# A change to a kernel

A Trainium2 kernel in raw Bass. Each change is traced through the code before it is run; then its result is given, and at the end why.

## The inputs

From the reference program:

~~~python
D_MODEL = 2048
BATCH = 1
SEQ = 256
DEPTH = 2
N_MIXERS = 3
EPS = 1e-6
SB_HEADS = 16
SB_HEAD_DIM = D_MODEL // SB_HEADS
SB_BLOCK = 128
GM_WIDTH = D_MODEL
GM_GROUPS = 16
GM_GROUP_DIM = GM_WIDTH // GM_GROUPS
GM_CHUNK = 128
RET_HEADS = 8
RET_QK_DIM = D_MODEL // RET_HEADS
RET_V_DIM = 2 * D_MODEL // RET_HEADS
RET_CHUNK = 128
ROPE_BASE = 10000.0
D_FF = -(-8 * D_MODEL // (3 * 256)) * 256
kernel_name = "hybrid_sb_gmlp_retention_trunk"
_drawn_inputs = setup_inputs
def setup_inputs(seed: int = 0) -> dict:
    key = jax.random.key(seed)
    ks = jax.random.split(key, 20)
    D, f32 = D_MODEL, jnp.float32
    n_sb = len(range(0, DEPTH, N_MIXERS))
    n_gm = len(range(1, DEPTH, N_MIXERS))
    n_ret = len(range(2, DEPTH, N_MIXERS))
    def w(k, shape, fan_in):
        return jax.random.normal(k, shape, f32) * (fan_in ** -0.5)
    def gain(k, shape):
        return 1.0 + 0.02 * jax.random.normal(k, shape, f32)
    return {
        "x": jax.random.normal(ks[0], (BATCH, SEQ, D), f32),
        "sb_norm": gain(ks[1], (n_sb, D)),
        "sb_w_qkv": w(ks[2], (n_sb, D, 3 * D), D),
        "sb_w_o": w(ks[3], (n_sb, D, D), D),
        "gm_norm": gain(ks[4], (n_gm, D)),
        "gm_w_in": w(ks[5], (n_gm, D, 2 * GM_WIDTH), D),
        "gm_v_norm": gain(ks[6], (n_gm, GM_WIDTH)),
        "gm_w_s": w(ks[7], (n_gm, GM_GROUPS, GM_CHUNK, GM_CHUNK), GM_CHUNK),
        "gm_b_s": 1.0 + 0.1 * jax.random.normal(ks[8], (n_gm, GM_GROUPS, GM_CHUNK), f32),
        "gm_w_o": w(ks[9], (n_gm, GM_WIDTH, D), GM_WIDTH),
        "ret_norm": gain(ks[10], (n_ret, D)),
        "ret_w_qkvg": w(ks[11], (n_ret, D, 6 * D), D),
        "ret_gn": gain(ks[12], (n_ret, 2 * D)),
        "ret_w_o": w(ks[13], (n_ret, 2 * D, D), 2 * D),
        "ffn_norm": gain(ks[14], (DEPTH, D)),
        "ffn_w_gate_up": w(ks[15], (DEPTH, D, 2 * D_FF), D),
        "ffn_w_down": w(ks[16], (DEPTH, D_FF, D), D_FF),
        "final_norm": gain(ks[17], (D,)),
    }
def setup_inputs(seed=0):
    import zlib
    import numpy as np
    out = dict(_drawn_inputs(seed))
    spreads = {}
    factors = {'sb_norm': 3.363,
     'gm_norm': 4.231,
     'gm_v_norm': 24.365,
     'ffn_norm': 3.083,
     'final_norm': 7.972,
     'gm_b_s': 2.741}
    for name, (base, spread) in spreads.items():
        noise = np.random.default_rng([zlib.crc32(name.encode()), seed]).standard_normal(out[name].shape)
        drawn = base * np.exp(spread * noise) if base else spread * noise
        out[name] = __import__('jax').numpy.asarray(drawn.astype(out[name].dtype))
    for name, factor in factors.items():
        out[name] = (out[name] * factor).astype(out[name].dtype)
    return out
~~~

## The kernel

This version passes the check below. Parts that the changes do not touch are left out, as marked.

~~~python
import concourse.bass as bass
from concourse import mybir
from contextlib import ExitStack
def hybrid_trunk(nc, x, sb_norm, sb_w_qkv, sb_w_o, gm_norm, gm_w_in, gm_v_norm, gm_w_s, gm_b_s, gm_w_o,
                 ffn_norm, ffn_w_gate_up, ffn_w_down, final_norm, out):
    f32 = mybir.dt.float32
    f32r = mybir.dt.float32r
    bf16 = mybir.dt.bfloat16
    ALU = mybir.AluOpType
    ACT = mybir.ActivationFunctionType
    AX = mybir.AxisListType
    P = 128
    Q = 32
    S, D = x.shape
    RT = S // P
    F = ffn_w_down.shape[1]
    CH = 512
    KD = D // P
    KF = F // P
    ND = D // CH
    NF = F // CH
    TC = CH // P
    A = (D - CH) // 2
# ... lines 24 to 27 left out
    RING = 4
    LEAD = 3
    KP = 2
    PD = KD // KP
    PF = KF // KP
    assert PD % RING == 0 and 2 * PF % RING == 0
    AT_QKV = 0
    AT_SBO = AT_QKV + 3 * ND * PD
    AT_UP = [AT_SBO + ND * PD, 0]
    AT_DOWN = [AT_UP[0] + 2 * NF * PD, 0]
    AT_GMI = AT_DOWN[0] + ND * PF
    AT_GMO = AT_GMI + 2 * ND * PD
    AT_UP[1] = AT_GMO + ND * PD
# ... lines 41 to 46 stand in the diff
    ctx = ExitStack()
    with ctx:
        def sb(name, shape, dt=f32):
            return ctx.enter_context(nc.sbuf_tensor(name, shape, dt))
        def sem(name):
            return ctx.enter_context(nc.semaphore(name))
        h = sb("h", [P, RT, D])
        xT = sb("xT", [P, KD, 2, S], f32r)
        xT_hi, xT_lo = xT[:, :, 0], xT[:, :, 1]
        raw = sb("raw", [P, RING, KP, CH])
# ... lines 57 to 59 left out
        res = sb("res", [P, RT, CH])
# ... lines 61 to 65 left out
        rows = sb("rows", [4 * KD, P])
# ... lines 67 to 79 left out
        HB = KF * S * 4
# ... lines 81 to 85 left out
        FREE = KD * S * 4
        CB = RT * CH * 4
        q_s = at("q_s", FREE, [P, RT, CH])
# ... lines 89 to 101 left out
        vn = at("vn", HB + FREE, [P, RT, D])
# ... lines 103 to 107 left out
        tp = [ctx.enter_context(nc.psum_tensor(f"tp{i}", [P, TC * S], f32)) for i in range(2)]
        raw_loaded = [sem(f"raw_loaded{i}") for i in range(RING)]
        hi_ready, lo_ready, used = sem("hi_ready"), sem("lo_ready"), sem("used")
        consts_filled, consts_ready = sem("consts_filled"), sem("consts_ready")
        first_loaded, rows_loaded = sem("first_loaded"), sem("rows_loaded")
        rows_turned, cols_ready = sem("rows_turned"), sem("cols_ready")
        x_loaded = [sem(f"x_loaded{c}") for c in range(ND)]
        x0_rest_loaded, w0_half_loaded = sem("x0_rest_loaded"), sem("w0_half_loaded")
        half_hi, half_lo, warm_filled = sem("half_hi"), sem("half_lo"), sem("warm_filled")
        n_turned = [sem(f"n{m}_turned") for m in range(4)]
        n_hi = [sem(f"n{m}_hi") for m in range(4)]
        n_lo = [sem(f"n{m}_lo") for m in range(4)]
# ... lines 120 to 122 left out
        q_out, k_out, v_out = sem("q_out"), sem("k_out"), sem("v_out")
# ... lines 124 to 128 left out
        res_ready = [sem(f"res_ready{i}") for i in range(4)]
# ... lines 130 to 144 left out
        out_r0, out_act, out_dve, stored = sem("out_r0"), sem("out_act"), sem("out_dve"), sem("stored")
# ... lines 146 to 155 left out
        def _(sp):
            def load_x(cs, done):
                sp.dma_start(h[:, :, cs], x[:, cs].rearrange("(r p) n -> p r n", p=P)).then_inc(done, 16)
            def load(base, it, per, p, src, k0):
                if not (base == 0 and isinstance(it, int) and it == 0 and p < RING):
# ... lines 161 to 178 stand in the diff
                with sp.Fori(first, w.shape[1] // CH) as c:
                    for p in range(PD):
# ... lines 181 to 187 stand in the diff
                            load(AT_UP[layer], i, 2 * PD, sec * PD + p, src, p * KP)
                down = ffn_w_down[layer].rearrange("(k p) n -> p k n", p=P)
                with sp.Fori(0, ND // 2) as i:
                    for cc in range(2):
# ... lines 192 to 215 stand in the diff
        @block.gpsimd
        def _(pool):
            for t, v in ((ident[:, :], 0.0), (below[:, :], 1.0), (upto[:, :], 1.0), (stop[:, :], 1.0),
# ... lines 219 to 229 left out
            for m, src in enumerate((ffn_norm[0], gm_norm[0], ffn_norm[1])):
                nc.gpsimd.dma_start(rows[m * KD:(m + 1) * KD, :],
                                    src.rearrange("(k p) -> k p", p=P)).then_inc(rows_loaded, 16)
            nc.gpsimd.dma_start(rows[3 * KD:4 * KD, :], gm_b_s[0]).then_inc(rows_loaded, 16)
# ... lines 234 to 238 left out
            nc.gpsimd.dma_start(gain_bc[:, :], gm_v_norm[0:1, :].to_broadcast([P, D])).then_inc(vgain_loaded, 16)
            power(1)
            pool.wait_ge(used, AT_GMI)
# ... lines 242 to 245 left out
            nc.gpsimd.dma_start(gain_bc[:, :], final_norm[0:1, :].to_broadcast([P, D])).then_inc(fgain_loaded, 16)
# ... lines 247 to 252 left out
        def _(act):
            act.dma_start(rows_first[:, :], sb_norm[0].rearrange("(k p) -> k p", p=P)).then_inc(first_loaded, 16)
            def split(base, it, per, p):
                act.wait_ge(raw_loaded[p % RING], 16 * fills(base, it, per, p))
                if not (base == 0 and isinstance(it, int) and it == 0 and p < RING):
                    act.wait_ge(used, base + it * per + p - RING + 1)
                nc.scalar.activation(w_hi[:, p % RING], raw[:, p % RING], ACT.Copy).then_inc(hi_ready, 1)
            def ahead(base, it, per, p):
                if not (base == AT_DOWN[1] and isinstance(it, int) and base + it * per + p + LEAD >= PIECES):
                    split(base, it, per, p + LEAD)
            def turned_gained(m, c, seen):
                act.wait_ge(n_turned[m], seen)
                for k in range(TC):
                    last = nc.scalar.activation(tile(xT_hi, c * TC + k),
                                                tp[0 if m or half(c) == 0 else 1][:, k * S:(k + 1) * S], ACT.Copy,
                                                scale=cols[:, bass.ds(c * TC + (m * KD + k), 1)])
                last.then_inc(n_hi[m], 1)
            def x_tiles_gained(ks, seen):
                act.wait_ge(n_turned[0], seen)
                for k in ks:
                    nc.scalar.activation(tile(xT_hi, k), tp[half(k // TC)][:, (k % TC) * S:(k % TC + 1) * S], ACT.Copy,
                                         scale=cols[:, k:k + 1]).then_inc(n_hi[0], 1)
            def split_half(p, n, done):
                ks = slice(n * KP // 2, (n + 1) * KP // 2)
                nc.scalar.activation(w_hi[:, p, ks], raw[:, p, ks], ACT.Copy).then_inc(done, 1)
# ... lines 278 to 282 left out
            def carry(which, m, c):
                act.wait_ge(res_ready[which], c + 1)
                nc.scalar.activation(h[:, :, bass.ds(c * CH, CH)], res[:, :, :], ACT.Copy)
                squares(m, c, res)
            def norm_chunk(which, m, c):
                carry(which, m, c)
                turned_gained(m, c, c + 1)
            def q_or_k(j, sec, dst, done, t_end):
                act.wait_ge(used, AT_QKV + j * (3 * PD) + t_end)
                if not isinstance(j, int):
                    act.wait_ge(qk_turned, j * 2 - 1 + sec)
                for r in range(RT):
                    last = nc.scalar.activation(dst[:, r], acc_at(j * 3 + sec, r), ACT.Copy, scale=rstd[:, 0, r:r + 1])
                last.then_inc(done, 1)
            def qkT_copy(g, second):
                act.wait_ge(qk_turned, g * 2 + (1 + second))
                nc.scalar.activation((kT if second else qT)[:, :, :], (k_t if second else q_t)[:, :, :],
                                     ACT.Copy).then_inc(qkT_ready, 1)
            def v_scaled(j):
                act.wait_ge(used, AT_QKV + j * (3 * PD) + 3 * PD)
# ... lines 303 to 305 left out
            def sigmoids(g, i):
                act.wait_ge(z_ready, g * HG + (i + 1))
                nc.scalar.activation(keep[:, :], tp[0][:, 0:ZW], ACT.Sigmoid, scale=-SB_SCALE)
                nc.scalar.activation(take[:, :], tp[0][:, 0:ZW], ACT.Sigmoid, scale=SB_SCALE).then_inc(sig_ready, 1)
            def probT_copy(g, i):
                act.wait_ge(pT_turned, g * HG + (i + 1))
                nc.scalar.activation(probT[:, :], tp[0][:, CH:CH + ZW], ACT.Copy).then_inc(pT_ready, 1)
# ... lines 313 to 316 left out
            def attention(g, t):
                if t == 1:
                    qkT_copy(g, 0)
                if t == 3:
                    qkT_copy(g, 1)
                for i in range(HG):
                    if t == 5 + 4 * i:
                        sigmoids(g, i)
                for i in range(HG):
                    if t == 9 + 4 * i:
                        o_high(g, i)
                    if t == 7 + 4 * i:
                        probT_copy(g, i)
            act.wait_ge(w0_half_loaded, 16)
            split_half(0, 0, half_hi)
            act.wait_ge(rows_turned, 1)
            nc.scalar.activation(cols[:, 0:KD], tp[1][:, 0:KD], ACT.Copy).then_inc(cols_ready, 1)
            act.wait_ge(cols_ready, 1)
            x_tiles_gained((0, 1), 1)
            act.wait_ge(raw_loaded[0], 16)
            split_half(0, 1, hi_ready)
            x_tiles_gained((2, 3), 2)
            act.wait_ge(raw_loaded[1], 16)
            split_half(1, 0, half_hi)
            split_half(1, 1, hi_ready)
            x_tiles_gained((4, 5), 3)
            split(AT_QKV, 0, 3 * PD, 2)
# ... lines 344 to 366 stand in the diff
                        v_scaled(j)
                    if with_attention:
                        attention(j - 1, t)
            qkv_round(0, False)
            with act.Fori(1, ND) as j:
                qkv_round(j, True)
            g = ND - 1
            for s in range(2 * PD):
                ahead(AT_SBO, 0, 2 * PD, s)
# ... lines 376 to 386 left out
                if s == 2 * PD - 1:
                    norm_chunk(0, 1, 0)
            def residual_rest(which, m, base, first):
                with act.Fori(first, ND) as c:
                    for p in range(PD):
                        ahead(base, c, PD, p)
                        if p == 1:
                            carry(which, m, c - 1)
# ... lines 395 to 402 stand in the diff
                last.then_inc(gate_ready[layer], 1)
            def hidden_high(layer, i):
                act.wait_ge(f_turned[layer], i + 1)
                nc.scalar.activation(hid_hi[:, bass.ds(i * TC, TC), :],
                                     tp[1][:, :].rearrange("p (k t) -> p k t", k=TC), ACT.Copy).then_inc(f_hi[layer], 1)
            def ffn_up(layer):
                m = 1 + 2 * layer
# ... lines 410 to 419 stand in the diff
                        if t == PD - 1:
                            act.wait_ge(f_res[layer], i)
                            gate_silu(layer, i)
# ... lines 423 to 425 left out
            for it in range(ND // 2):
                for t in range(2 * PF):
                    ahead(AT_DOWN[0], it, 2 * PF, t)
                    if t == PD and it == 0:
                        hidden_high(0, NF - 1)
                    c = 2 * it + t // PF - 1
                    if t % PF == 1 and c >= 0:
# ... lines 433 to 440 stand in the diff
            def ws_evac(n):
# ... lines 442 to 458 stand in the diff
                        gelu(c, [vn[:, r, bass.ds(c * CH, CH)] for r in range(RT)])
            def y_high(c):
                act.wait_ge(y_turned, c + 1)
                nc.scalar.activation(hid_hi[:, bass.ds(c * TC, TC), :],
                                     tp[0][:, :].rearrange("p (k t) -> p k t", k=TC), ACT.Copy).then_inc(y_hi, 1)
            def u_chunk(c, carried):
                for p in range(PD):
                    ahead(AT_GMI + ND * PD, c, PD, p)
# ... lines 467 to 482 left out
            def final_squares(c):
                act.wait_ge(res_ready[3], c + 1)
# ... lines 485 to 487 left out
            for it in range(ND // 2):
                for t in range(2 * PF):
                    ahead(AT_DOWN[1], it, 2 * PF, t)
                    if t == PD and it == 0:
                        hidden_high(1, NF - 1)
# ... lines 493 to 495 left out
                        final_squares(1)
            for r in range(RT):
                act.wait_ge(res_ready[3], ND + r)
# ... lines 499 to 504 stand in the diff
                dve.wait_ge(hi_ready, base + it * per + p + 1)
                nc.vector.tensor_tensor(w_lo[:, p % RING], raw[:, p % RING], w_hi[:, p % RING].bitcast(f32),
                                        ALU.subtract).then_inc(lo_ready, 1)
            def ahead(base, it, per, p):
                if not (base == AT_DOWN[1] and isinstance(it, int) and base + it * per + p + LEAD >= PIECES):
                    split(base, it, per, p + LEAD)
            def gained_low(m, c, seen):
                dve.wait_ge(n_hi[m], seen)
                for k in range(TC):
                    last = nc.vector.scalar_tensor_tensor(
                        out=tile(xT_lo, c * TC + k), in0=tp[0 if m or half(c) == 0 else 1][:, k * S:(k + 1) * S],
                        scalar=cols[:, bass.ds(c * TC + (m * KD + k), 1)], in1=tile(xT_hi, c * TC + k).bitcast(f32),
                        op0=ALU.mult, op1=ALU.subtract)
                last.then_inc(n_lo[m], 1)
            def x_tiles_low(ks):
                for k in ks:
                    dve.wait_ge(n_hi[0], k // 2 * 2 + 2)
                    nc.vector.scalar_tensor_tensor(
                        out=tile(xT_lo, k), in0=tp[half(k // TC)][:, (k % TC) * S:(k % TC + 1) * S],
                        scalar=cols[:, k:k + 1], in1=tile(xT_hi, k).bitcast(f32), op0=ALU.mult,
                        op1=ALU.subtract).then_inc(n_lo[0], 1)
# ... lines 526 to 530 left out
            def turn_res(p, ready, seen, done):
                units = ((0, 1), (2,), (3,), (4,), (5,), (6, 7))[p] if p < 6 else ()
                if p == 0:
                    dve.wait_ge(ready, seen)
                for n in units:
                    for b in (2 * (n % 2), 2 * (n % 2) + 1):
                        a = n // 2
                        last = nc.vector.transpose(
                            tp[0][b * Q:(b + 1) * Q, :].rearrange("p (k r q t) -> p k r q t", k=TC, r=RT, q=4)[:, :, :, a],
                            res[a * Q:(a + 1) * Q, :, :].rearrange("p r (k q c) -> p k r q c", k=TC, q=4)[:, :, :, b])
                if p == 5:
                    last.then_inc(done, 1)
            def mean_square(m, seen):
                dve.wait_ge(n_sq[m], seen)
                nc.vector.tensor_reduce(out=total[:, m, :], in_=sumsq[:, m], op=ALU.add, axis=AX.X).then_inc(n_step[m], 1)
                dve.wait_ge(n_step[m], 1)
                nc.vector.tensor_scalar(total[:, m, :], total[:, m, :], 1.0 / D, EPS, ALU.mult,
                                        ALU.add).then_inc(n_total[m], 1)
            def add_residual(which, chunk, seen, dst):
# ... lines 550 to 560 stand in the diff
                        a = n // 2
# ... lines 562 to 568 stand in the diff
                dve.wait_ge(sig_ready, n)
                nc.vector.tensor_tensor_scan(left[:, ZW - 1::-1], keep[:, ZW - 1::-1], stop[:, ZW - 1::-1], 1.0,
                                             ALU.mult, ALU.max).then_inc(scan_ready, 1)
                dve.wait_ge(scan_ready, n)
# ... lines 573 to 582 left out
            def attention(g, t):
                for i in range(HG):
                    if t == 5 + 4 * i:
                        break_stick(g, i)
                for i in range(HG):
                    if t == 9 + 4 * i:
                        o_low(g, i)
# ... lines 590 to 592 left out
            x_tiles_low((0, 1))
            split_half(0, 1, hi_ready, 1, lo_ready)
            x_tiles_low((2, 3))
            split_half(1, 0, half_hi, 2, half_lo)
            split_half(1, 1, hi_ready, 2, lo_ready)
            x_tiles_low((4, 5))
            split(AT_QKV, 0, 3 * PD, 2)
            x_tiles_low((6, 7))
# ... lines 601 to 615 stand in the diff
            g = ND - 1
            for s in range(2 * PD):
                ahead(AT_SBO, 0, 2 * PD, s)
                for i in range(HG):
# ... lines 620 to 641 left out
            def up_out(layer, i):
                dve.wait_ge(used, AT_UP[layer] + 2 * PD + i * (2 * PD))
# ... lines 644 to 649 left out
            def turn_hidden(layer, i, n):
                if n == 0:
                    dve.wait_ge(f_res[layer], i + 1)
                for b in (2 * (n % 2), 2 * (n % 2) + 1):
                    a = n // 2
                    last = nc.vector.transpose(
                        tp[1][b * Q:(b + 1) * Q, :].rearrange("p (k r q t) -> p k r q t", k=TC, r=RT, q=4)[:, :, :, a],
                        res[a * Q:(a + 1) * Q, :, :].rearrange("p r (k q c) -> p k r q c", k=TC, q=4)[:, :, :, b])
                if n == 7:
                    last.then_inc(f_turned[layer], 1)
            def hidden_low(layer, i):
                dve.wait_ge(f_hi[layer], i + 1)
                ks = bass.ds(i * TC, TC)
                nc.vector.tensor_tensor(hid_lo[:, ks, :], tp[1][:, :].rearrange("p (k t) -> p k t", k=TC),
                                        hid_hi[:, ks, :].bitcast(f32), ALU.subtract).then_inc(f_lo[layer], 1)
            def ffn_up(layer):
# ... lines 666 to 675 stand in the diff
                with dve.Fori(1, NF) as i:
                    for t in range(2 * PD):
                        ahead(AT_UP[layer], i, 2 * PD, t)
# ... lines 679 to 685 left out
            for it in range(ND // 2):
                for t in range(2 * PF):
# ... lines 688 to 693 left out
                    if c:
                        turn_res(t % PF, res_ready[1], c, n_turned[2])
                    if t % PF == 7 and c:
                        gained_low(2, c - 1, c)
                    if t % PF == PF - 1:
                        if c:
                            dve.wait_ge(n_sq[2], c)
                        add_residual(1, c, AT_DOWN[0] + (c + 1) * PF, res[:, :, :])
            def v_stats(c):
                dve.wait_ge(gelu_ready, c + 1)
# ... lines 704 to 718 stand in the diff
                        v_stats(c)
            def norm_v(r):
                dve.wait_ge(n_rstd[5], 1)
                nc.vector.tensor_scalar(vn[:, r], vn[:, r], moments[:, r, 0:1], rstd[:, 5, r:r + 1], ALU.subtract,
                                        ALU.mult).then_inc(vn_step, 1)
                dve.wait_ge(vn_step, r + 1)
                nc.vector.tensor_tensor(vn[:, r], vn[:, r], gain_bc[:, :], ALU.mult).then_inc(vn_ready, 1)
# ... lines 726 to 807 left out
            def last_add(r):
                nc.vector.tensor_tensor(h[:, r, last_cs], acc_at(ND - 1, r), h[:, r, last_cs],
                                        ALU.add).then_inc(res_ready[3], 1)
                dve.wait_ge(res_ready[3], ND + r)
# ... lines 812 to 827 left out
            scaled(h[:, 0, last_cs], res[:, 0], 0).then_inc(out_r0, 1)
            dve.wait_ge(used, PIECES)
            last_add(1)
            last_rstd(1)
            scaled(h[:, 1, 0:A], h[:, 1, 0:A], 1).then_inc(out_dve, 1)
            dve.wait_ge(last_gained, 2)
            scaled(h[:, 1, last_cs], res[:, 1], 1).then_inc(out_dve, 1)
        @block.tensor
        def _(pe):
            def piece(base, it, per, p, chunk, k0, K, hi, lo, first=False):
                if first and p < 2:
                    pe.wait_ge(half_lo, p + 1)
                else:
                    pe.wait_ge(lo_ready, base + it * per + p + 1)
                for k in range(KP):
                    kt = k0 + k
                    if first:
                        if p == 0 and k == KP // 2:
                            turn_x0(1, x0_rest_loaded)
                        if p < 2 and k == KP // 2:
                            pe.wait_ge(lo_ready, p + 1)
                        pe.wait_ge(n_lo[0], kt + 1)
                    for r in range(RT):
                        rs = slice(r * P, (r + 1) * P)
                        dst = acc_at(chunk, r)
                        nc.tensor.matmul(dst, hi[:, kt, rs], w_hi[:, p % RING, k], start=(kt == 0), stop=False)
                        nc.tensor.matmul(dst, hi[:, kt, rs], w_lo[:, p % RING, k], start=False, stop=False)
                        last = nc.tensor.matmul(dst, lo[:, kt, rs], w_hi[:, p % RING, k], start=False,
                                                stop=(kt == K - 1))
                last.then_inc(used, 1)
            def turn(dst, src):
                for k in range(TC):
                    for r in range(RT):
                        last = nc.tensor.transpose(dst[:, k * S + r * P:k * S + (r + 1) * P],
                                                   src[:, r, k * P:(k + 1) * P], ident[:, :])
                return last
            def turn_rows(dst, src, n):
                nc.tensor.transpose(dst, src[:, :], ident[0:n, 0:n]).then_inc(rows_turned, 1)
            def turn_x(c):
                pe.wait_ge(x_loaded[c], 16)
                if c == 1:
                    pe.wait_ge(cols_ready, 1)
                if c >= 2:
                    pe.wait_ge(n_lo[0], TC * (c - 1))
                turn(tp[c % 2], h[:, :, c * CH:(c + 1) * CH]).then_inc(n_turned[0], 1)
            def turn_x0(u, loaded):
# ... lines 874 to 878 left out
                last.then_inc(n_turned[0], 1)
# ... lines 880 to 883 left out
            def scores(g, i):
# ... lines 885 to 889 left out
                for r in range(RT):
                    keys = (r + 1) * P
                    dst = tp[0][:, r * P:r * P + keys]
# ... lines 893 to 903 left out
            def values(g, i):
# ... lines 905 to 908 left out
                hs = slice(i * P, (i + 1) * P)
                for n, (dst, cs) in enumerate(((o, slice(0, 2 * P)), (o[:, P:2 * P], slice(2 * P, 3 * P)))):
                    last = nc.tensor.matmul(dst, v_f[:, n, hs], probT[:, cs], start=(n == 0), stop=(n == 1))
                last.then_inc(o_ready, 1)
            def attention(g, t):
                for i in range(HG):
                    if t == 5 + 4 * i:
                        scores(g, i)
                for i in range(HG):
                    if t == 9 + 4 * i:
# ... lines 919 to 948 stand in the diff
                if p * KP >= (ND - 1) * TC and c == 0:
                    pe.wait_ge(o_lo, p * KP + KP)
                elif s == 0:
# ... lines 952 to 954 left out
                piece(AT_SBO, 0, 2 * PD, s, c, p * KP, KD, hid_hi, hid_lo)
# ... lines 956 to 963 left out
            pe.wait_ge(res_ready[0], 1)
            turn(tp[0], res).then_inc(n_turned[1], 1)
            def residual_rest(which, base, hi, lo, first):
                with pe.Fori(first, ND) as c:
                    for p in range(PD):
                        piece(base, c, PD, p, c, p * KP, KD, hi, lo)
                    pe.wait_ge(res_ready[which], c)
# ... lines 971 to 984 stand in the diff
                            pe.wait_ge(gate_ready[layer], i)
                        if t == PD:
                            pe.wait_ge(f_res[layer], i)
                        piece(AT_UP[layer], i, 2 * PD, t, t // PD, (t % PD) * KP, KD, xT_hi, xT_lo)
                pe.wait_ge(gate_ready[layer], NF)
                pe.wait_ge(f_lo[layer], NF - 1)
            ffn_up(0, 0)
            for it in range(ND // 2):
                for t in range(2 * PF):
                    p = t % PF
                    if t == PF - 2 and it == 0:
                        pe.wait_ge(f_lo[0], NF)
                    if t == PF and it == 0:
                        pe.wait_ge(f_res[0], NF)
# ... lines 999 to 1021 stand in the diff
                    piece(AT_GMI, c, PD, p, c, p * KP, KD, xT_hi, xT_lo)
            def u_chunk(c, first):
                pe.wait_ge(gelu_ready, c + (ND - 1))
                for p in range(PD):
                    piece(AT_GMI + ND * PD, c, PD, p, c, p * KP, KD, xT_hi, xT_lo)
                    if p == 6:
                        pe.wait_ge(ws_cur_ready, c + 1)
                        if first:
# ... lines 1030 to 1039 left out
            for p in range(PD):
# ... lines 1041 to 1043 left out
                if p == 1:
                    pe.wait_ge(y_ready, ND)
                    turn(tp[0], res).then_inc(y_turned, 1)
# ... lines 1047 to 1050 left out
            for it in range(ND // 2):
                for t in range(2 * PF if it == 0 else ROWWISE):
                    p = t % PF
                    if t == PF - 2 and it == 0:
                        pe.wait_ge(f_lo[1], NF)
                    if t == PF and it == 0:
                        pe.wait_ge(f_res[1], NF)
                    if t == PF and it > 0:
                        pe.wait_ge(res_ready[3], it * 2)
                    piece(AT_DOWN[1], it, 2 * PF, t, t // PF, p * KP, KF, hid_hi, hid_lo)
                    if t == PF + 2:
                        pe.wait_ge(res_ready[3], it * 2 + 1)
            it = ND // 2 - 1
            for r in range(RT):
                rs = slice(r * P, (r + 1) * P)
                dst = acc_at(1, r)
                for t in range(ROWWISE, 2 * PF):
# ... lines 1068 to 1075 left out
                    if r == RT - 1:
                        last.then_inc(used, 1)
# ... lines 1078 to 1081 left out
def kernel(**inputs):
# ... lines 1083 to 1096 left out
    rows, width = arrays["in_x"].shape
# ... lines 1098 to 1101 left out
~~~

## The check

Each version is built for the chip and then run in the instruction-level simulator with its race detector on. The run must end, and the outputs must be finite and agree with the reference within bounds. A version can fail by a data race, a semaphore race, a deadlock, NaN or inf, wrong values, a read of memory that it has not written, or a refusal by the build. The simulator fills memory that was never written with NaN and refuses most reads of bytes that still belong to an earlier tile.

## Change 1, to the kernel above

~~~diff
--- before.py
+++ after.py
@@ -41,6 +41,12 @@
     AT_DOWN[1] = AT_UP[1] + 2 * NF * PD
     PIECES = AT_DOWN[1] + ND * PF
     LATE = PD - TC // KP
+    QK_FIRST = {15: (0, (0, 1)), 16: (0, (2, 3)), 17: (0, (4, 5)), 18: (0, (6, 7)), 19: (1, (0, 1)), 20: (1, (2,)),
+                21: (1, (3, 4)), 22: (1, (5, 6)), 23: (1, (7,))}
+    QK_ROUND = {PD * (1 + second) + 1 + n: (second, units) for second in range(2)
+                for n, units in enumerate(((0, 1), (2,), (3,), (4,), (5,), (6,), (7,)))}
+    PAIR = [(c, p) for ps in (range(LATE), range(LATE, PD)) for c in range(2) for p in ps]
+    FIRST = PAIR + [(2, p) for p in range(PD)]
     SBO_PAIR = [(c, p) for c in range(2) for p in range(LATE)] + [(c, p) for p in range(LATE, PD) for c in range(2)]
     def half(v):
         return v % 2
@@ -161,18 +167,23 @@
                     sp.wait_ge(lo_ready, base + it * per + p - RING + 1)
                 sp.dma_start(raw[:, p % RING], src[:, k0:k0 + KP, :]).then_inc(raw_loaded[p % RING], 16)
             qkv = sb_w_qkv[0].rearrange("(k p) n -> p k n", p=P)
-            def qkv_body(j, first):
+            def first_round():
+                for t, (sec, p) in enumerate(FIRST):
+                    src = qkv[:, :, sec * D:sec * D + CH]
+                    if t == 0:
+                        sp.dma_start(raw[:, 0, 0:KP // 2], src[:, 0:KP // 2, :]).then_inc(w0_half_loaded, 16)
+                        load_x(slice(0, CH // 2), x_loaded[0])
+                        sp.dma_start(raw[:, 0, KP // 2:KP], src[:, KP // 2:KP, :]).then_inc(raw_loaded[0], 16)
+                        load_x(slice(CH // 2, CH), x0_rest_loaded)
+                        continue
+                    if t in (2, 3, 5):
+                        c = {2: 1, 3: 2, 5: 3}[t]
+                        load_x(slice(c * CH, (c + 1) * CH), x_loaded[c])
+                    load(AT_QKV, 0, 3 * PD, t, src, p * KP)
+            def qkv_body(j):
                 for sec in range(3):
                     src = qkv[:, :, bass.ds(j * CH + sec * D, CH)]
                     for p in range(PD):
-                        if first and sec == 0 and p == 0:
-                            sp.dma_start(raw[:, 0, 0:KP // 2], src[:, 0:KP // 2, :]).then_inc(w0_half_loaded, 16)
-                            load_x(slice(0, CH // 2), x_loaded[0])
-                            sp.dma_start(raw[:, 0, KP // 2:KP], src[:, KP // 2:KP, :]).then_inc(raw_loaded[0], 16)
-                            load_x(slice(CH // 2, CH), x0_rest_loaded)
-                            continue
-                        if first and sec == 0 and 2 <= p < ND + 1:
-                            load_x(slice((p - 1) * CH, p * CH), x_loaded[p - 1])
                         load(AT_QKV, j, 3 * PD, sec * PD + p, src, p * KP)
             def square(base, w, first=0):
                 src = w.rearrange("(k p) n -> p k n", p=P)
@@ -181,7 +192,9 @@
                         load(base, c, PD, p, src[:, :, bass.ds(c * CH, CH)], p * KP)
             def ffn(layer):
                 up = ffn_w_gate_up[layer].rearrange("(k p) n -> p k n", p=P)
-                with sp.Fori(0, NF) as i:
+                for t, (sec, p) in enumerate(PAIR):
+                    load(AT_UP[layer], 0, 2 * PD, t, up[:, :, sec * F:sec * F + CH], p * KP)
+                with sp.Fori(1, NF) as i:
                     for sec in range(2):
                         src = up[:, :, bass.ds(i * CH + sec * F, CH)]
                         for p in range(PD):
@@ -192,24 +205,26 @@
                         src = down[:, :, bass.ds(i * (2 * CH) + cc * CH, CH)]
                         for p in range(PF):
                             load(AT_DOWN[layer], i, 2 * PF, cc * PF + p, src, p * KP)
-            qkv_body(0, True)
+            first_round()
             with sp.Fori(1, ND) as j:
-                qkv_body(j, False)
+                qkv_body(j)
             w_o = sb_w_o[0].rearrange("(k p) n -> p k n", p=P)
             for s, (c, p) in enumerate(SBO_PAIR):
                 load(AT_SBO, 0, 2 * PD, s, w_o[:, :, c * CH:(c + 1) * CH], p * KP)
             square(AT_SBO, sb_w_o[0], 2)
             ffn(0)
             w_in = gm_w_in[0].rearrange("(k p) n -> p k n", p=P)
+            for t, (c, p) in enumerate(PAIR):
+                load(AT_GMI, 0, 2 * PD, t, w_in[:, :, c * CH + D:(c + 1) * CH + D], p * KP)
             for sec in range(2):
-                with sp.Fori(0, ND) as c:
+                with sp.Fori(2 * (1 - sec), ND) as c:
                     for p in range(PD):
                         load(AT_GMI + sec * ND * PD, c, PD, p, w_in[:, :, bass.ds(c * CH + (1 - sec) * D, CH)], p * KP)
             square(AT_GMO, gm_w_o[0])
             ffn(1)
             o = out.rearrange("(r p) n -> p r n", p=P)
             for done, n, r, cs in ((out_r0, 1, 0, slice(0, D)), (out_dve, 1, 1, slice(0, A)),
-                                   (out_act, 1, 1, slice(A, D - CH)), (out_dve, 2, 1, slice(D - CH, D))):
+                                   (out_dve, 2, 1, slice(D - CH, D))):
                 sp.wait_ge(done, n)
                 sp.dma_start(o[:, r, cs], h[:, r, cs]).then_inc(stored, 16)
             sp.wait_ge(stored, 16 * 4)
@@ -344,23 +359,27 @@
             x_tiles_gained((6, 7), 3)
             def qkv_round(j, with_attention):
                 for t in range(3 * PD):
-                    if not with_attention and t in (1, 2):
-                        x_tiles_gained(range((t + 1) * TC, (t + 2) * TC), 3 + t)
+                    if not with_attention and t == 1:
+                        x_tiles_gained(range(2 * TC, 3 * TC), 4)
                     ahead(AT_QKV, j, 3 * PD, t)
                     if not with_attention:
+                        if t == 8:
+                            x_tiles_gained(range(3 * TC, 4 * TC), 5)
                         if 3 <= t < 3 + ND:
                             c = t - 3
                             if c:
                                 act.wait_ge(n_sq[0], c)
+                            if c == ND - 1:
+                                act.wait_ge(x_loaded[c], 16)
                             squares(0, c, h[:, :, c * CH:(c + 1) * CH])
                         if t == 6:
                             act.wait_ge(rows_turned, 2)
                             nc.scalar.activation(cols[:, KD:5 * KD], tp[0][:, 0:4 * KD],
                                                  ACT.Copy).then_inc(cols_ready, 1)
-                    if t == PD - 1:
+                    if t == (PD - 1 if with_attention else PD + LATE - 1):
                         if not with_attention:
                             act.wait_ge(n_rstd[0], 1)
-                        q_or_k(j, 0, q_s, q_out, PD)
+                        q_or_k(j, 0, q_s, q_out, t + 1)
                     if t == 2 * PD - 1:
                         q_or_k(j, 1, k_s, k_out, 2 * PD)
                     if t == 3 * PD - 1:
@@ -395,8 +414,8 @@
                         if p == 6:
                             turned_gained(m, c - 1, c)
             residual_rest(0, 1, AT_SBO, 2)
-            def gate_silu(layer, i):
-                act.wait_ge(used, AT_UP[layer] + PD + i * (2 * PD))
+            def gate_silu(layer, i, pieces=PD):
+                act.wait_ge(used, AT_UP[layer] + pieces + i * (2 * PD))
                 for r in range(RT):
                     last = nc.scalar.activation(gate[:, r], acc_at(0, r), ACT.Silu,
                                                 scale=rstd[:, 1 + 2 * layer, r:r + 1])
@@ -410,10 +429,12 @@
                 for t in range(2 * PD):
                     ahead(AT_UP[layer], 0, 2 * PD, t)
                     if t == 1:
-                        norm_chunk(2 * layer, m, ND - 1)
-                    if t == PD - 1:
+                        carry(2 * layer, m, ND - 1)
+                    if t == 6:
+                        turned_gained(m, ND - 1, ND)
+                    if t == PD + LATE - 1:
                         act.wait_ge(n_rstd[m], 1)
-                        gate_silu(layer, 0)
+                        gate_silu(layer, 0, PD + LATE)
                 with act.Fori(1, NF) as i:
                     for t in range(2 * PD):
                         ahead(AT_UP[layer], i, 2 * PD, t)
@@ -433,8 +454,8 @@
                         carry(1, 2, c)
                     if t % PF == 6 and c >= 0:
                         turned_gained(2, c, c + 1)
-            def gelu(c, dst):
-                act.wait_ge(used, AT_GMI + PD + c * PD)
+            def gelu(c, dst, pieces=PD):
+                act.wait_ge(used, AT_GMI + pieces + c * PD)
                 for r in range(RT):
                     last = nc.scalar.activation(dst[r], acc_at(c, r), ACT.Gelu_apprx_tanh, scale=rstd[:, 2, r:r + 1])
                 last.then_inc(gelu_ready, 1)
@@ -442,17 +463,22 @@
                 act.wait_ge(ws_turned, n + 1)
                 nc.scalar.activation(wsT[:, n * 8:(n + 1) * 8, :], tp[1][:, :].rearrange("p (g t) -> p g t", g=8),
                                      ACT.Copy).then_inc(wsT_ready, 1)
-            for p in range(PD):
-                ahead(AT_GMI, 0, PD, p)
-                if p == 1:
-                    norm_chunk(1, 2, ND - 1)
-                if p == 5:
+            for t in range(2 * PD):
+                ahead(AT_GMI, 0, 2 * PD, t)
+                if t == 1:
+                    carry(1, 2, ND - 1)
+                if t == 6:
+                    turned_gained(2, ND - 1, ND)
+                if t == 5:
                     ws_evac(0)
-                if p == 7:
+                if t == 7:
+                    ws_evac(1)
+                if t == PD + LATE - 1:
                     act.wait_ge(n_rstd[2], 1)
-                    gelu(0, [vn[:, r, 0:CH] for r in range(RT)])
-                    ws_evac(1)
-            with act.Fori(1, ND) as c:
+                    gelu(0, [vn[:, r, 0:CH] for r in range(RT)], PD + LATE)
+                if t == 2 * PD - 1:
+                    gelu(1, [vn[:, r, CH:2 * CH] for r in range(RT)])
+            with act.Fori(2, ND) as c:
                 for p in range(PD):
                     ahead(AT_GMI, c, PD, p)
                     if p == PD - 1:
@@ -499,6 +525,8 @@
                 mean_squares(r, ND - 1).then_inc(n_sq[4], 1)
             act.wait_ge(rstd_r[1], 1)
             nc.scalar.activation(h[:, 1, A:D - CH], h[:, 1, A:D - CH], ACT.Copy, scale=rstd[:, 4, 1:2]).then_inc(out_act, 1)
+            act.wait_ge(out_act, 1)
+            act.dma_start(out.rearrange("(r p) n -> p r n", p=P)[:, 1, A:D - CH], h[:, 1, A:D - CH]).then_inc(stored, 16)
         @block.vector
         def _(dve):
             def split(base, it, per, p):
@@ -550,11 +578,22 @@
                 dve.wait_ge(used, seen)
                 nc.vector.tensor_tensor(dst, acc_both(chunk), h[:, :, bass.ds(chunk * CH, CH)],
                                         ALU.add).then_inc(res_ready[which], 1)
-            def turn_qk(j, t):
-                second = t > 2 * PD
+            def turn_x(c, units):
+                if 0 in units:
+                    dve.wait_ge(x_loaded[c], 16)
+                for n in units:
+                    for b in (2 * (n % 2), 2 * (n % 2) + 1):
+                        a = n // 2
+                        last = nc.vector.transpose(
+                            tp[c % 2][b * Q:(b + 1) * Q, :].rearrange("p (k r q t) -> p k r q t", k=TC, r=RT,
+                                                                       q=4)[:, :, :, a],
+                            h[a * Q:(a + 1) * Q, :, c * CH:(c + 1) * CH].rearrange("p r (k q c) -> p k r q c", k=TC,
+                                                                                   q=4)[:, :, :, b])
+                if 7 in units:
+                    last.then_inc(n_turned[0], 1)
+            def turn_qk(j, second, units):
                 src, dst, ready = (k_s, k_t, k_out) if second else (q_s, q_t, q_out)
-                units = ((0, 1), (2,), (3,), (4,), (5,), (6,), (7,))[(t - 1) % PD]
-                if t % PD == 1:
+                if 0 in units:
                     dve.wait_ge(ready, j + 1)
                 for n in units:
                     for b in (2 * (n % 2), 2 * (n % 2) + 1):
@@ -562,7 +601,7 @@
                         last = nc.vector.transpose(
                             dst[b * Q:(b + 1) * Q, :, :].rearrange("p k (r q t) -> p k r q t", r=RT, q=4)[:, :, :, a],
                             src[a * Q:(a + 1) * Q, :, :].rearrange("p r (k q c) -> p k r q c", k=TC, q=4)[:, :, :, b])
-                if t % PD == PD - 1:
+                if 7 in units:
                     last.then_inc(qk_turned, 1)
             def break_stick(g, i):
                 n = g * HG + (i + 1)
@@ -601,15 +640,21 @@
             dve.wait_ge(consts_ready, 5)
             def qkv_round(j, with_attention):
                 for t in range(3 * PD):
-                    if t in (1, 2) and not with_attention:
-                        x_tiles_low(range((t + 1) * TC, (t + 2) * TC))
+                    if t == 1 and not with_attention:
+                        x_tiles_low(range(2 * TC, 3 * TC))
                     ahead(AT_QKV, j, 3 * PD, t)
-                    if t == 6 and not with_attention:
-                        mean_square(0, ND)
+                    if not with_attention:
+                        if 2 <= t < 8:
+                            turn_x(3, ((0, 1), (2,), (3,), (4,), (5,), (6, 7))[t - 2])
+                        if t == 7:
+                            mean_square(0, ND)
+                        if t == 9:
+                            x_tiles_low(range(3 * TC, 4 * TC))
                     if with_attention:
                         attention(j - 1, t)
-                    if t > PD and t % PD:
-                        turn_qk(j, t)
+                    qk = QK_ROUND if with_attention else QK_FIRST
+                    if t in qk:
+                        turn_qk(j, *qk[t])
             qkv_round(0, False)
             with dve.Fori(1, ND) as j:
                 qkv_round(j, True)
@@ -666,10 +711,11 @@
                 m = 1 + 2 * layer
                 for t in range(2 * PD):
                     ahead(AT_UP[layer], 0, 2 * PD, t)
-                    if t == 1:
-                        gained_low(m, ND - 1, ND)
+                    turn_res(t, res_ready[2 * layer], ND, n_turned[m])
                     if t == 2:
                         mean_square(m, ND)
+                    if t == 7:
+                        gained_low(m, ND - 1, ND)
                     if t == 2 * PD - 1:
                         dve.wait_ge(n_rstd[m], 1)
                         up_out(layer, 0)
@@ -704,15 +750,18 @@
                 for r in range(RT):
                     last = nc.vector.bn_stats(tile(stats[:, r], c), vn[:, r, bass.ds(c * CH, CH)])
                 last.then_inc(stats_ready, 1)
-            for p in range(PD):
-                ahead(AT_GMI, 0, PD, p)
-                if p == 1:
+            for t in range(2 * PD):
+                ahead(AT_GMI, 0, 2 * PD, t)
+                turn_res(t, res_ready[1], ND, n_turned[2])
+                if t == 2:
+                    mean_square(2, ND)
+                if t == 7:
                     gained_low(2, ND - 1, ND)
-                if p == 2:
-                    mean_square(2, ND)
-                if p == PD - 1:
+                if t == 2 * PD - 2:
                     v_stats(0)
-            with dve.Fori(1, ND) as c:
+                if t == 2 * PD - 1:
+                    v_stats(1)
+            with dve.Fori(2, ND) as c:
                 for p in range(PD):
                     ahead(AT_GMI, c, PD, p)
                     if p == PD - 1:
@@ -919,30 +968,33 @@
                         values(g, i)
                     if t == 7 + 4 * i:
                         turn_prob(g, i)
-            def qkv_round(j, with_attention):
+            def first_round():
+                for t, (sec, p) in enumerate(FIRST):
+                    if sec == 2 and p == 0:
+                        pe.wait_ge(q_out, 1)
+                    piece(AT_QKV, 0, 3 * PD, t, sec, p * KP, KD, xT_hi, xT_lo, first=sec == 0)
+                    if t < 2:
+                        turn_x(1 + t)
+                    if t == 5:
+                        pe.wait_ge(rows_loaded, 4 * 16)
+                        turn_rows(tp[0][:, 0:4 * KD], rows, 4 * KD)
+            def qkv_round(j):
                 for sec in range(3):
                     for p in range(PD):
                         t = sec * PD + p
-                        if p == 0 and (with_attention or sec == 2):
+                        if p == 0:
                             pe.wait_ge((k_out, v_out, q_out)[sec], j + (1 if sec == 2 else 0))
-                        piece(AT_QKV, j, 3 * PD, t, j * 3 + sec, p * KP, KD, xT_hi, xT_lo,
-                              first=not with_attention and sec == 0)
-                        if not with_attention and t < 3:
-                            turn_x(1 + t)
-                        if not with_attention and t == 5:
-                            pe.wait_ge(rows_loaded, 4 * 16)
-                            turn_rows(tp[0][:, 0:4 * KD], rows, 4 * KD)
-                        if with_attention:
-                            attention(j - 1, t)
+                        piece(AT_QKV, j, 3 * PD, t, j * 3 + sec, p * KP, KD, xT_hi, xT_lo)
+                        attention(j - 1, t)
             warm_up(7)
             pe.wait_ge(consts_ready, 1)
             pe.wait_ge(first_loaded, 16)
             turn_rows(tp[1][:, 0:KD], rows_first, KD)
             turn_x0(0, x_loaded[0])
             warm_up(4)
-            qkv_round(0, False)
+            first_round()
             with pe.Fori(1, ND) as j:
-                qkv_round(j, True)
+                qkv_round(j)
             g = ND - 1
             pe.wait_ge(k_out, ND)
             for s, (c, p) in enumerate(SBO_PAIR):
@@ -971,14 +1023,12 @@
             residual_rest(0, AT_SBO, hid_hi, hid_lo, 2)
             def ffn_up(layer, which):
                 m = 1 + 2 * layer
-                for t in range(2 * PD):
-                    p = t % PD
-                    if t < PD and t * KP % TC == 0:
-                        pe.wait_ge(n_lo[m], t * KP // TC + 1)
-                    piece(AT_UP[layer], 0, 2 * PD, t, t // PD, p * KP, KD, xT_hi, xT_lo)
-                    if t == 1:
+                for t, (sec, p) in enumerate(PAIR):
+                    if sec == 0 and p * KP % TC == 0:
+                        pe.wait_ge(n_lo[m], p * KP // TC + 1)
+                    if sec == 1 and p == 0:
                         pe.wait_ge(res_ready[which], ND)
-                        turn(tp[0], res).then_inc(n_turned[m], 1)
+                    piece(AT_UP[layer], 0, 2 * PD, t, sec, p * KP, KD, xT_hi, xT_lo)
                 with pe.Fori(1, NF) as i:
                     for t in range(2 * PD):
                         if t == 0:
@@ -999,23 +1049,20 @@
                     piece(AT_DOWN[0], it, 2 * PF, t, t // PF, p * KP, KF, hid_hi, hid_lo)
                     if t % PF == 1 and t + it > 1:
                         pe.wait_ge(res_ready[1], it * 2 + t // PF)
-            for p in range(PD):
-                if p * KP % TC == 0:
+            for t, (c, p) in enumerate(PAIR):
+                if c == 0 and p * KP % TC == 0:
                     pe.wait_ge(n_lo[2], p * KP // TC + 1)
-                piece(AT_GMI, 0, PD, p, 0, p * KP, KD, xT_hi, xT_lo)
-                if p == 1:
+                if c == 1 and p == 0:
                     pe.wait_ge(res_ready[1], ND)
-                    turn(tp[0], res).then_inc(n_turned[2], 1)
-                if p in (5, 7):
-                    n = (p - 5) // 2
+                piece(AT_GMI, 0, 2 * PD, t, c, p * KP, KD, xT_hi, xT_lo)
+                if t in (5, 7):
+                    n = (t - 5) // 2
                     pe.wait_ge(ws_loaded, 16)
                     if n:
                         pe.wait_ge(wsT_ready, 1)
                     for g in range(8):
                         last = nc.tensor.transpose(tp[1][:, g * P:(g + 1) * P], ws_raw[:, n * 8 + g, :], ident[:, :])
                     last.then_inc(ws_turned, 1)
-            for p in range(PD):
-                piece(AT_GMI + PD, 0, PD, p, 1, p * KP, KD, xT_hi, xT_lo)
             with pe.Fori(2, ND) as c:
                 pe.wait_ge(gelu_ready, c - 1)
                 for p in range(PD):
~~~

### Trace

1. The hunks in order, with PD=8, KP=2, TC=4, ND=4, RING=4, NF=11, PF=22.
   - Constants: `LATE`=6. `PAIR` is (0,0..5),(1,0..5),(0,6),(0,7),(1,6),(1,7). `FIRST` adds (2,0..7). `QK_FIRST` and `QK_ROUND` place the q/k turns.
   - SP: the first QKV round, the first up round and the first two GMI chunks load in `PAIR` order. The third output store moves off SP.
   - ACT QKV: x chunk 3 is gained at t=8, there is a new `x_loaded` wait, and `q_or_k` moves to t=13.
   - ACT up and GMI: `carry` is split from `turned_gained`; gate and gelu are later; the GMI prologue has 16 pieces.
   - ACT tail: waits `out_act` and issues a DMA that increments `stored`.
   - DVE: new `turn_x` (h to tp[1]), reworked `turn_qk`, `turn_res` for the last chunks, `v_stats(0)` and `v_stats(1)` static.
   - PE: `first_round`, `ffn_up` and GMI follow `PAIR`; the turns of x chunk 3 and of the last res chunks are gone.

2. Do the engines agree on piece order? SP enumerates `FIRST` with slot t%4, source column sec*D and k0=p*KP. PE calls `piece(AT_QKV, 0, 3 * PD, t, sec, p * KP, ...)` on the same list. Piece 6 is sec 1 with k 0,1 on both; piece 12 is sec 0 with k 12,13. ACT and DVE split by t alone. For up, columns are `sec*F`, and the loop resumes at i=1. For GMI, `c*CH+D` is taken for c=0,1, then `Fori(2 * (1 - sec), ND)` gives c=2,3 for sec 0 and 0..3 for sec 1. Counts are 24, 16 and 16+16, so the `AT_` bases still hold.

3. Can interleaved accumulation groups clear each other? The Trainium skill states that a first matmul clears bits over its bank in the quadrants written. `tp` takes 2 x 4 KiB, four banks, leaving four for `acc`. The body of `acc_at` is left out, but chunks 0 and 1 with two rows must already be distinct, since `SBO_PAIR` interleaves c=0 and c=1 the same way. `start=(kt == 0)` occurs at t=0 and t=6, `stop` at t=13 and t=15. The groups stay apart.

4. When are the accumulators read and reused in QKV round 0? `q_or_k(j, 0, q_s, q_out, t + 1)` at t=13 waits `used` >= 14, exactly after piece 13, which ends sec 0. k waits 16. Sec 2 shares sec 0's banks, and PE waits `q_out` >= 1 at t=16. Round 1 waits `k_out` 1, `v_out` 1, `q_out` 2, as before. In rounds j >= 1, t+1 is 8, the old value.

5. x chunk 3: is tp[1] free when DVE starts at t=2? Its earlier content is chunk 1. ACT's reads of tiles 4..7 end by `n_hi[0]` >= 8, and DVE waits for that in `x_tiles_low((6, 7))` before the round. DVE's own reads precede its writes on a strict FIFO queue. Moreover, DVE at t=1 waits `n_hi[0]` up to 12. PE's write of tp[1] precedes `n_turned[0]`=3. `turn_rows` at t=5 goes to tp[0], after piece 5's wait on `n_lo[0]` >= 12 covers both readers of chunk 2. No two engines meet in a bank.

6. Are the blocks and operands right? `turn_x` takes 512 columns as k=4, q=4, c=32, and unit n covers source quadrant n//2 and two destination quadrants. The units (0,1),(2,),(3,),(4,),(5,),(6,7) cover all sixteen pairs. The form equals `turn_res`, an fp32 write into PSUM, which the Trainium skill's PSUM page allows VectorE. h is loaded: `dve.wait_ge(x_loaded[c], 16)` precedes unit 0.

7. Can `n_turned[0]` be met by the wrong increment, now that PE and DVE both raise it? PE gives 1 to 4, DVE the fifth. DVE reaches it only after waiting `n_hi[0]` >= 12, which ACT gives after `n_turned[0]` >= 4. The fifth therefore cannot stand in for the fourth.

8. Readers of chunk 3: ACT at t=8 waits 5 and reads tp[1]. DVE at t=9 waits `n_hi[0]` 14 for tiles 12,13, which sit in the first bank of tp[1] while ACT can be only on 14,15 in the second. The removed early gain had protected ACT's squares of chunk 3; `act.wait_ge(x_loaded[c], 16)` at c=3 replaces it. PE piece 12 waits `n_lo[0]` >= 13.

9. Does that ring stall? SP issues x chunk 3 before load 5. Load 4 needs only `lo_ready` >= 1. DVE `ahead(2)` splits piece 5, so x 3 is already issued. ACT at t=8 needs DVE t=7, which needs split 10 and `n_sq`=4 for `mean_square`; ACT gives both by t=7. Piece 12 is split at t=9 on both engines, ahead of PE's need. At t=13 ACT needs pieces 12,13 only, whose splits are done. No cycle.

10. q/k turns: q units run at t=15..18 after ACT's t=13; k units at t=19..23 after t=15. Each list covers 0..7 and increments once on 7, where `last` is set. `QK_ROUND` gives 9..15 and 17..23, the old places. `q_s` is rewritten only after `qk_turned` >= 1, k after 2.

11. Up round 0, layer 0. DVE `turn_res` at t=0..5 waits `res_ready` >= 4 and writes tp[0]. Chunk 2's readers are ordered before: DVE's `gained_low` follows `n_hi`. At t >= 6 the units are empty and no increment follows. ACT `carry` at t=1 reads res beside DVE's read. ACT gains at t=6, DVE lows at t=7, PE waits `n_lo[m]` >= 4 at t=12. PE pieces 0..5 need only `n_lo` 1..3, so `used` advances.

12. Bank reuse there: sec 1 shares chunk 3's banks, and `pe.wait_ge(res_ready[which], ND)` precedes t=6. Sec 0 shares chunk 2's banks, covered by `res_ready[which]` >= 3 after the last loop trip. The gate waits `used` base+14, matching t=13. `up_out` at t=15 may overwrite res: DVE has passed `mean_square`, whose `n_sq` wait covers ACT's carry, and PE no longer reads res. Layer 1 follows the same lines with `res_ready[2]`.

13. GMI: sec 0's banks are free through PE's wait `it*2 + t//PF` = 3; the c=1 group waits `res_ready[1]` >= 4 at t=6. `gelu(0)` waits base+14, `gelu(1)` base+16. PE at c=2 waits `gelu_ready` 1 and at c=3 waits 2, the matching banks. `v_stats(0)` at t=14 follows ACT's t=13, `v_stats(1)` follows t=15. vn shares bytes with the hidden arena, but `used` past `AT_GMI` ends the down reads. `ws_evac(0)` at t=5 feeds PE's `wsT_ready` wait at t=7, and `ws_evac(1)` no longer sits behind gelu, so nothing blocks.

14. Output store: is h complete when ACT starts its DMA? Queue order alone would not show it; `act.wait_ge(out_act, 1)` does, on the activation's own increment. SP issues three stores and ACT one, so 16*4 is the full sum and no smaller value is waited on. Ranges 0:A, A:D-CH and D-CH:D are disjoint.

15. Weighing: no wrong count, bank clash or cycle appears. The riskiest access is DVE's transpose of h chunk 3 into tp[1], closed by `x_tiles_low` waiting on `n_hi[0]` and by the new `x_loaded` waits. Residual doubt lies in the left-out bodies of `acc_at` and the GMO prologue. The forecast is a pass.

Verdict before the run: it passes the check (chance of passing: 90 in 100).

### Result

The version failed with a data race.

~~~text
RaceCondition: Single-core race (core 0)
WRITE(tp1) without proper synchronization with prior op READ(tp1) which is DVE instruction #10, but this WRITE is only synchronized with DVE instructions through #9.
Prior Instruction I-3879 : DVE TensorScalarPtr wait:S[n0_hi]>=6 out=[dt.float32r@xT_set+2304:[[8192, 128], [1, 256]]] in=[dt.float32@tp1_set:[[1024, 128], [1, 256]], dt.float32@cols_set+4:[[80, 128], [1, 1]], dt.float32@xT_set+2048:[[8192, 128], [1, 256]]] op0=AluOpType.mult reverse0=False op1=AluOpType.subtract reverse1=False apply_transpose=False is_tensor_scalar_addr=False is_scalar_tensor_tensor=True is_tensor_tensor_scan=False negate_second_output=False  update:S[n0_lo]++1
Current Instruction I-3904 : DVE StreamTranspose wait:S[x_loaded3]>=16 out=[dt.float32@tp1_set:[[1024, 32], [128, 8], [1, 32]]] in=[dt.float32@h_set+1536:[[4096, 32], [128, 4], [2048, 2], [1, 32]]] 
~~~

## Why change 1 failed

Another version passed the same check. Against the failing version:

~~~diff
--- before.py
+++ after.py
@@ -581,6 +581,7 @@
             def turn_x(c, units):
                 if 0 in units:
                     dve.wait_ge(x_loaded[c], 16)
+                    dve.wait_ge(n_lo[0], TC * (c - 1))
                 for n in units:
                     for b in (2 * (n % 2), 2 * (n % 2) + 1):
                         a = n // 2
~~~

Change 1 moves the turn of x chunk 3 from PE to DVE but loses one of its waits. PE's `turn_x` has `pe.wait_ge(n_lo[0], TC * (c - 1))`, which is 8 for c=3. The DVE `turn_x` waits only `x_loaded[c]`.

I-3879 is the low part of tile 4: its hi operand starts at `xT_set+2048`, with 512 elements per tile, and it reads the first 256 columns of `tp1`. I-3904 is a transpose of the new `turn_x` that overwrites `tp1`.

The waits before it prove little about DVE's own reads. DVE at t=1 reaches `n_hi[0]` >= 12; ACT's side of that follows PE's turn of chunk 2, which waited `n_lo[0]` >= 4. Piece 1 also waits `n_lo[0]` >= 4 and `lo_ready` >= 2, neither of which reaches tile 4. Tile 4's increment is the fifth, so the order likely does not reach tile 4, as "through #9" suggests.

The deciding rule follows the message: an earlier read on DVE must be covered by a wait or an explicit drain before DVE overwrites the bytes. The added `dve.wait_ge(n_lo[0], TC * (c - 1))` covers tiles 4 to 7.

On trn2 harm is unlikely (not run). The Trainium skill's VectorE page says that the next op normally waits for the pipe to empty, though one that is not held starts earlier; here several DVE ops lie between this read and the write. For the chip the repair mainly satisfies the checker.

On a chip. Only the checker objects to this; by the code and the pages no harm to the result on a chip follows (not run).

The trace in hindsight. Step 5 went wrong: "DVE's own reads precede its writes on a strict FIFO queue." It took queue order as the ordering the race detector accepts, and closed the one pair that the message reports. Its next support, that DVE waits `n_hi[0]` up to 12, covers ACT's reads; followed back through PE it does not reach DVE's own read of tile 4.

The removed PE turn carried `n_lo[0]` >= 8, and the printed `turn_x` showed it with no counterpart on DVE. Step 15 repeated the error by naming this access as closed.

Step 11 gave "`gained_low` follows `n_hi`" for the `tp[0]` turns, which does not order DVE's own reads either. What does for layer 0's down and the GMI turns is DVE's wait on `res_ready`, incremented by its own `add_residual` after `gained_low`.

To carry over. When work moves to another engine, carry over each wait of the old issuer, including one on a semaphore that the new engine increments itself. This race detector wants a wait or an explicit drain even for a read and a later overwrite on one DVE queue.
